# A change to a kernel

A Trainium2 kernel in raw Bass. Each change is traced through the code before it is run; then its result is given, and at the end why.

## The inputs

From the reference program:

~~~python
D_MODEL = 1024
BATCH = 1
SEQ = 512
DEPTH = 1
HG_HEADS = 4
HG_DIM = 128
HG_WIDTH = HG_HEADS * HG_DIM
HG_CHUNK = 64
AT_HEADS = 8
AT_KV_GROUPS = 2
AT_HEAD_DIM = 64
AT_WIDTH = AT_HEADS * AT_HEAD_DIM
AT_KV_WIDTH = AT_KV_GROUPS * AT_HEAD_DIM
Q_LORA = 256
IDX_HEADS = 8
IDX_DIM = 64
TOPK_MAX = 256
Q_BLOCK = 128
REL_BUCKETS = 32
REL_MAX_DIST = 128
D_FF = 4 * D_MODEL
EPS = 1e-6
IN_WIDTHS = (HG_WIDTH, HG_WIDTH, HG_WIDTH, HG_WIDTH,
             Q_LORA, AT_KV_WIDTH, AT_KV_WIDTH,
             IDX_DIM, IDX_HEADS,
             D_MODEL, D_MODEL)
IN_COLS = sum(IN_WIDTHS)
kernel_name = "hybrid_hgrn2_dsa_gated_block"
_drawn_inputs = setup_inputs
def setup_inputs(seed: int = 0) -> dict:
    key = jax.random.key(seed)
    ks = jax.random.split(key, 20)
    f32 = jnp.float32
    def w(k, shape, fan_in):
        return jax.random.normal(k, shape, f32) * (fan_in ** -0.5)
    def gain(k, shape):
        return 1.0 + 0.02 * jax.random.normal(k, shape, f32)
    return {
        "x": jax.random.normal(ks[0], (BATCH, SEQ, D_MODEL), f32),
        "attn_norm_g": gain(ks[1], (DEPTH, D_MODEL)),
        "w_in": w(ks[2], (DEPTH, D_MODEL, IN_COLS), D_MODEL),
        "hgrn_lb_logits": jax.random.normal(ks[3], (DEPTH + 1, HG_WIDTH), f32),
        "hgrn_norm_g": gain(ks[4], (DEPTH, HG_WIDTH)),
        "w_up_hgrn": w(ks[5], (DEPTH, HG_WIDTH, D_MODEL), HG_WIDTH),
        "q_norm_g": gain(ks[6], (DEPTH, Q_LORA)),
        "w_uq": w(ks[7], (DEPTH, Q_LORA, AT_WIDTH), Q_LORA),
        "w_iq": w(ks[8], (DEPTH, Q_LORA, IDX_HEADS * IDX_DIM), Q_LORA),
        "idx_k_norm_g": gain(ks[9], (DEPTH, IDX_DIM)),
        "idx_k_norm_b": 0.02 * jax.random.normal(ks[10], (DEPTH, IDX_DIM), f32),
        "rel_bias": 0.5 * jax.random.normal(ks[11], (REL_BUCKETS, AT_HEADS), f32),
        "w_up_attn": w(ks[12], (DEPTH, AT_WIDTH, D_MODEL), AT_WIDTH),
        "w_o": w(ks[13], (DEPTH, D_MODEL, D_MODEL), D_MODEL),
        "mlp_norm_g": gain(ks[14], (DEPTH, D_MODEL)),
        "w_mlp_in": w(ks[15], (DEPTH, D_MODEL, D_FF), D_MODEL),
        "w_mlp_out": w(ks[16], (DEPTH, D_FF, D_MODEL), D_FF),
        "final_norm_g": gain(ks[17], (D_MODEL,)),
    }
def setup_inputs(seed=0):
    import zlib
    import numpy as np
    out = dict(_drawn_inputs(seed))
    spreads = {}
    factors = {'hgrn_norm_g': 8.0,
     'q_norm_g': 6.429,
     'idx_k_norm_g': 6.682,
     'idx_k_norm_b': 7.197,
     'mlp_norm_g': 3.286,
     'final_norm_g': 2.863}
    for name, (base, spread) in spreads.items():
        noise = np.random.default_rng([zlib.crc32(name.encode()), seed]).standard_normal(out[name].shape)
        drawn = base * np.exp(spread * noise) if base else spread * noise
        out[name] = __import__('jax').numpy.asarray(drawn.astype(out[name].dtype))
    for name, factor in factors.items():
        out[name] = (out[name] * factor).astype(out[name].dtype)
    return out
~~~

## The kernel

This version passes the check below. Parts that the changes do not touch are left out, as marked.

~~~python
from contextlib import ExitStack
import numpy as np
import concourse.bass as bass
from concourse import mybir
F32 = mybir.dt.float32
F32R = mybir.dt.float32r
I32 = mybir.dt.int32
ALU = mybir.AluOpType
ACT = mybir.ActivationFunctionType
AX = mybir.AxisListType
P = 128
T = 512
D = 1024
NT = T // P
# ... lines 15 to 17 left out
C = P
LEVELS = 7
AH, DH = 8, 64
GR = 2
QL = 256
IH = 8
TOPK = 128
# ... lines 25 to 27 left out
NEG = -1.0e30
FILL = -3.0e38
TAKEN = -3.4e38
SLAB = 1024
# ... lines 32 to 38 stand in the diff
FB = 512
NFB = F // FB
PER_FB = 8
NSLAB = NPLAN + NFB * PER_FB
AT_SLAB = {k: n for n, k in reversed(list(enumerate(PLAN)))}
K_IDENT, K_MASK, K_RESET, K_CAUSAL = 0, P, P + LEVELS * 64, P + LEVELS * 64 + T
# ... lines 45 to 52 left out
def build(nc, x, slabs, vecs, consts, onehot, rel_bias, final_g, out):
    with ExitStack() as ctx:
        at = [0]
        base = 16512
        def place(name, off_kb, cols, dt=F32, rows=P):
            return nc.alloc_sbuf_tensor_at(name, [rows, cols], dt, offset=base + int(off_kb * 1024))
# ... lines 59 to 86 left out
        cql = place("cql", 149, 2 * T, F32R)
        kd = place("kd", 88, NT * GR * P)
        ikn = place("ikn", 92, NT * P)
# ... lines 90 to 98 stand in the diff
        hO = place("hO", 113, NT * HGW)
        oah = place("oah", 153, HG * T, F32R)
        oal = place("oal", 161, HG * T, F32R)
        bt = place("bt", 129, AH * WIN)
# ... lines 103 to 106 left out
        et = [place(f"et{i}", 177 + 2 * i, T) for i in range(2)]
# ... lines 108 to 135 left out
        nmx, esum = small[:, 104:136], small[:, 136:168]
# ... lines 137 to 140 left out
        resum = small[:, 224:226]
# ... lines 142 to 148 left out
        bank = [ctx.enter_context(nc.psum_tensor(f"bank{b}", [P, 512], F32)) for b in range(8)]
        scratch = nc.dram_tensor("bias_rows", [AH, BT_LEN], F32).ap()
# ... lines 151 to 153 left out
        full = [sem(f"full{b}") for b in range(8)]
        free = [sem(f"free{b}") for b in range(8)]
        const_in, fg_in, y_in, out_done = sem("const_in"), sem("fg_in"), sem("y_in"), sem("out_done")
        ident_in, vec_in = sem("ident_in"), sem("vec_in")
        x_in = [sem(f"x_in{t}") for t in range(NT)]
        names = ("sq_done rs_done xn_done hTh_done cqn_done kd_done stat_done mv_done ikn_done wix_done "
# ... lines 160 to 166 stand in the diff
        side = {n: [] for n in range(NPLAN)}
        uses = [0] * 8
        def take(b):
            uses[b] += 1
            return b, uses[b] - 1
        tiles = {}
        for n, (kind, j) in enumerate(PLAN):
# ... lines 174 to 180 stand in the diff
                tiles[n] = [None]
            elif kind in ("iq", "uq"):
# ... lines 183 to 192 stand in the diff
                    proj_use[b] += 1
                    r += 1
        for n in range(NPLAN):
# ... lines 196 to 202 stand in the diff
        def nextb():
            b = SIDEB[rot[0] % 4]
            rot[0] += 1
            return take(b)
        n_c0, n_c1, n_hf, n_iq, n_uq = (AT_SLAB[k, 0] for k in ("c0", "c1", "hf", "iq", "uq"))
        n_hq, n_hi, n_hg, n_ga, n_ua, n_gb, n_ub, n_wo = (
            AT_SLAB[k, 0] for k in ("hq", "hi", "hg", "ga", "ua", "gb", "ub", "wo"))
        units = [(i, h) for i in range(NT) for h in range(AH)]
        NU = len(units)
        idx_units = [(i, h) for i in (1, 2, 3) for h in range(IH)]
        rounds = TOPK // 8
        def spread(steps, first, last):
            span = last - first + 1
            for q, s in enumerate(steps):
                side[first + q * span // len(steps)].append(s)
        def file(n, *steps):
            side[n].extend(steps)
        file(n_hf + 2, ("bias_rows",))
        file(n_hq, ("log", 0), ("log", 1))
        file(n_hq + 1, ("log", 2), ("log", 3))
        file(n_hq + 2, ("diff", 0))
        file(n_hq + 3, ("diff", 1))
        n_lv = n_hq + 4
        for l in range(LEVELS):
            file(n_lv + l, ("mul", l))
            if 2 <= l + 1 < LEVELS:
                file(n_lv + l, ("diff", l + 1))
            if l:
                file(n_lv + l, ("put", l - 1))
        L_DIAG = 2
        file(n_lv + L_DIAG, ("diag",))
        file(n_lv + L_DIAG + 1, ("dput",))
        n_de = n_lv + LEVELS
# ... lines 236 to 245 stand in the diff
                file(n_ch + c, ("kT", c))
# ... lines 247 to 267 stand in the diff
        top_at, n_top = {}, 0
# ... lines 269 to 279 stand in the diff
                    for i in s[1]:
                        top_at[i, s[2]] = n_top
                        n_top += 1
        N_TOP = n_top
        mlp_bank = [(b, PRO + proj_use[b] if b < 4 else uses[b]) for b in range(8)]
        assert len({PRO + v for v in proj_use}) == 1
        MLP_K = [4, 0, 5, 6, 7, 1, 2, 3]
        MB = PRO + proj_use[0] + 1
        MB2 = [uses[4 + t] + 1 for t in range(NT)]
        by_count, seen = {}, 0
        for n, (kind, j) in enumerate(PLAN):
            if kind in ("c0", "hi", "hg", "wo") and j % 4 != 3:
# ... lines 292 to 294 left out
        def used_up(n):
            if n in by_count:
                return slab_used, by_count[n]
            b, u = c1_bank if tiles[n] == "side" else tiles[n][-1]
            return full[b], u + 1
# ... lines 300 to 365 left out
        ob3 = ob[:, :].rearrange("p (t c) -> p t c", t=NT)
# ... lines 367 to 376 left out
        def _(sp):
# ... lines 378 to 397 left out
            for n in range(SLOTS, NPLAN):
                load(n)
                if n == n_hf + 8:
                    for b, u in BK["bias_rows",]:
                        sp.wait_ge(free[b], u + 1)
                    sp.dma_start(scratch, rbias[:, :]).then_inc(S["scr_done"], 16)
            sp.wait_ge(S["mxl_done"], KD_)
# ... lines 405 to 408 left out
            sp.wait_ge(full[b], u + 1)
# ... lines 410 to 417 left out
            for q, (t, c) in enumerate(parts_out):
                sp.wait_ge(S["fin_done"], q + 1)
# ... lines 420 to 422 left out
        def _(pool):
# ... lines 424 to 428 left out
            def rsqrt_mean(dst, src, n, width):
                chain(pool.tensor_scalar(dst, src, 1.0 / width, EPS, ALU.mult, ALU.add))
                return pool.tensor_tensor(dst, dst, mhalf[:, 0:n], ALU.pow)
            chain(pool.memset(mhalf, -0.5))
            pool.memset(hA[:, :], 0.0).then_inc(S["a_zero"], 1)
            for t in range(NT):
# ... lines 435 to 446 stand in the diff
                if s[0] == "index":
                    _, u, i, h = s
                    if h == IH - 1:
                        pool.wait_ge(S["acc_done"], u + 1)
# ... lines 451 to 457 left out
                if s[0] == "attn" and s[1] < NU:
                    u = s[1]
                    i, h = units[u]
                    if u == 0:
                        b, n_ = BK["flip", AH // 2 - 1][0]
                        pool.wait_ge(free[b], n_ + 1)
                        b, n_ = BK["out", NT - 1][0]
                        pool.wait_ge(full[b], n_ + 1)
# ... lines 466 to 480 left out
            pool.wait_ge(full[b], u + 1)
# ... lines 482 to 485 left out
            pool.tensor_tensor(r2y, rsy, rsy, ALU.mult).then_inc(S["ry_done"], 1)
# ... lines 487 to 492 left out
        def _(act):
            def hi(n):
# ... lines 495 to 499 left out
            def wait_full(bu):
                act.wait_ge(full[bu[0]], bu[1] + 1)
# ... lines 502 to 512 left out
            for k in range(KD_):
                act.wait_ge(full[k], 1)
# ... lines 515 to 523 left out
            def evict(n):
# ... lines 525 to 534 left out
                if kind == "c1":
                    b, u = c1_bank
                    wait_full(c1_bank)
                    act.activation(ikT[:, :], bank[b][0:DH + IH, :], ACT.Copy).then_inc(free[b], 1)
                if kind == "hf":
                    b, u = tiles[n][0]
                    wait_full((b, u))
                    act.activation(hF[:, j * T:(j + 1) * T], bank[b][:, :], ACT.Sigmoid).then_inc(free[b], 1)
                if kind in ("iq", "uq"):
# ... lines 544 to 551 stand in the diff
                                           scale=scale).then_inc(S[signal], 1)
                if kind == "hq":
                    b, u = tiles[n][0]
                    wait_full((b, u))
                    act.activation(hQ[:, j * T:(j + 1) * T], bank[b][:, :], ACT.Copy).then_inc(free[b], 1)
                if kind == "hi" and j == 3:
                    for t, (b, u) in enumerate(tiles[n]):
                        wait_full((b, u))
                        act.activation(hV3[:, t, :], bank[b][:, :], ACT.Copy).then_inc(free[b], 1)
                if kind == "hg" and j == 3:
                    for t, (b, u) in enumerate(tiles[n]):
                        wait_full((b, u))
                        act.activation(hSG3[:, t, :], bank[b][:, :], ACT.Tanh, scale=0.5).then_inc(S["th_done"], 1)
                if kind == "ga":
                    b, u = tiles[n][0]
                    wait_full((b, u))
                    if j == 0:
                        act.wait_ge(S["acc_done"], len(idx_units))
                        act.wait_ge(S["scr_done"], 16)
# ... lines 571 to 575 left out
                if kind == "ub":
                    for q, (b, u) in enumerate(tiles[n]):
                        m = 2 * j + q
                        act.wait_ge(S["mix_done"], m + 1)
                        act.activation(mxh3[:, m, :], tha3[:, m, :], ACT.Copy).then_inc(S["mxh_done"], 1)
                    if j == 3:
                        act.dma_start(y3[:, :, :], x.rearrange("b (t p) d -> p (b t) d", p=P)).then_inc(y_in, 16)
            def do_side(s):
                k = s[0]
                if k == "ikT":
                    b, u = BK[s][0]
                    wait_full((b, u))
                    act.activation(iks[:, :], bank[b][:, 0:NT * (DH + IH)], ACT.Copy).then_inc(free[b], 1)
                if k == "cqT":
                    for q in range(2):
                        copy_out(cqh3[:, q, :], BK[s][q], "cqh_done", scale=vec[:, V_Q + q:V_Q + q + 1])
                if k == "kdT":
# ... lines 593 to 598 left out
                    act.activation(ikh[:, :], ikd[:, :], ACT.Copy).then_inc(S["ikh_done"], 1)
                if k == "index":
                    _, u, i, h = s
# ... lines 602 to 608 stand in the diff
                                   scale=DH ** -0.5).then_inc(free[b], 1)
                if k == "log":
                    j = s[1]
# ... lines 612 to 639 left out
                if k == "bt":
                    wait_full(BK["out", NT - 1][0])
                    act.wait_ge(S["scr_done"], 16)
                    src = bass.AP(tensor=scratch.tensor, offset=0, ap=[[1, P], [BT_LEN, AH], [1, WIN]])
# ... lines 644 to 655 left out
                if k == "attn":
                    u = s[1]
                    bq, btp, bv = BK[s]
                    if btp is not None:
                        v = u - 2
# ... lines 661 to 667 stand in the diff
                        i, h = units[u]
                        act.wait_ge(free[bq[0]], bq[1] + 1)
                        w = W_of(i)
                        act.activation(tt[u % 3][:, 0:w], tt[u % 3][:, 0:w], ACT.Exp, scale=-1.0,
                                       bias=nmx[:, u:u + 1], accum_out=esum[:, u:u + 1]).then_inc(S["e_done"], 1)
                if k == "obT":
                    for q in range(4):
                        copy_out(obh3[:, q, :], BK[s][q], "obh_done")
# ... lines 676 to 681 left out
            for n in range(NPLAN):
                hi(n + AHEAD)
                if n in EARLY:
                    evict(n)
                for s in side[n]:
                    do_side(s)
                if n not in EARLY:
# ... lines 689 to 705 left out
            def relu(m, it):
                act.wait_ge(full[m], in_use(m, it) + 1)
                act.activation(rt[m % 2][:, :], bank[m][:, :], ACT.Relu).then_inc(free[m], 1)
                act.wait_ge(free[m], in_use(m, it) + 1)
                act.activation(hv3[:, m, :], rt[m % 2][:, :], ACT.Square).then_inc(S["hv_done"], 1)
# ... lines 711 to 713 left out
            def block_(it):
                act.wait_ge(full[7], it + MB2[3])
# ... lines 716 to 770 left out
        def _(dve):
            def lo(n):
                s = n % SLOTS
                dve.wait_ge(hi_done, n + 1)
                dve.tensor_tensor(wlo[s][:, :], raw[s][:, :], whi[s][:, :].bitcast(F32),
                                  ALU.subtract).then_inc(lo_done, 1)
            def wait_full(bu):
                dve.wait_ge(full[bu[0]], bu[1] + 1)
            for t in range(NT):
                dve.wait_ge(S["rs_done"], t + 1)
                dve.tensor_scalar(xs3[:, t, :], xs3[:, t, :], rsx[:, t:t + 1], None,
                                  ALU.mult).then_inc(S["xn_done"], 1)
            lo(0)
            dve.wait_ge(vec_in, 16)
            dve.tensor_tensor(lbd, vec[:, V_LB0:V_LB0 + 4], vec[:, V_LB1:V_LB1 + 4],
                              ALU.subtract).then_inc(S["lbd_done"], 1)
            dve.tensor_scalar(ghg, vec[:, V_HG:V_HG + 4], 0.5, None, ALU.mult).then_inc(S["ghg_done"], 1)
            def lo_scaled(dst, bu, scale, hi_ap, hi_sem, val):
                dve.wait_ge(S[hi_sem], val)
                dve.scalar_tensor_tensor(out=dst, in0=bank[bu[0]][:, :], scalar=scale, in1=hi_ap.bitcast(F32),
                                         op0=ALU.mult, op1=ALU.subtract).then_inc(free[bu[0]], 1)
# ... lines 792 to 795 left out
            dve.tensor_scalar(oml, lb, -1.0, 1.0, ALU.mult, ALU.add).then_inc(S["lb_done"], 1)
            lo(2)
            def evict(n):
                kind, j = PLAN[n]
                if kind == "hf":
# ... lines 801 to 804 left out
                    dve.tensor_scalar(f, f, oml[:, j:j + 1], lb[:, j:j + 1], ALU.mult, ALU.add).then_inc(S["f_done"], 1)
                    dve.wait_ge(S["f_done"], j + 1)
                    dve.tensor_scalar(k, f, -1.0, 1.0, ALU.mult, ALU.add).then_inc(S["k_done"], 1)
# ... lines 808 to 817 stand in the diff
                            ins = dve.scalar_tensor_tensor(out=dst[h][rows_lo(h), :], in0=bank[b][rows_hi(h), 0:w],
                                                           scalar=scale, in1=dst[h][rows_hi(h), :].bitcast(F32),
                                                           op0=ALU.mult, op1=ALU.subtract)
                        ins.then_inc(free[b], 1)
                if kind == "hg" and j == 3:
                    for t, (b, u) in enumerate(tiles[n]):
                        dve.wait_ge(S["th_done"], t + 1)
                        dve.scalar_tensor_tensor(out=hSG3[:, t, :], in0=hSG3[:, t, :], scalar=1.0, in1=bank[b][:, :],
                                                 op0=ALU.add, op1=ALU.mult).then_inc(free[b], 1)
                if kind == "ua":
                    for q, (b, u) in enumerate(tiles[n]):
                        m = 2 * j + q
                        wait_full((b, u))
                        gb, gu = tiles[n_ga + m][0]
                        dve.wait_ge(free[gb], gu + 1)
                        dve.scalar_tensor_tensor(out=tha3[:, m, :], in0=tha3[:, m, :], scalar=1.0, in1=bank[b][:, :],
                                                 op0=ALU.add, op1=ALU.mult).then_inc(free[b], 1)
                if kind == "ub":
                    for q, (b, u) in enumerate(tiles[n]):
# ... lines 837 to 840 left out
                        dve.scalar_tensor_tensor(out=thb3[:, m, :], in0=thb3[:, m, :], scalar=1.0, in1=bank[b][:, :],
                                                 op0=ALU.add, op1=ALU.mult).then_inc(free[b], 1)
                    for q, (b, u) in enumerate(tiles[n]):
                        m = 2 * j + q
                        dve.wait_ge(free[b], u + 1)
                        dve.tensor_tensor(tha3[:, m, :], tha3[:, m, :], thb3[:, m, :], ALU.add).then_inc(S["mix_done"], 1)
                    for q in range(2):
                        m = 2 * j + q
                        dve.wait_ge(S["mxh_done"], m + 1)
                        dve.tensor_tensor(mxl3[:, m, :], tha3[:, m, :], mxh3[:, m, :].bitcast(F32),
                                          ALU.subtract).then_inc(S["mxl_done"], 1)
                if kind == "wo" and j % 4 == 3:
# ... lines 853 to 855 left out
                    for t, (b, u) in enumerate(tiles[n]):
                        wait_full((b, u))
                        yy = y3[:, t, half * 512:(half + 1) * 512]
                        dve.scalar_tensor_tensor(out=yy, in0=bank[b][:, :], scalar=0.5, in1=yy,
                                                 op0=ALU.mult, op1=ALU.add).then_inc(free[b], 1)
            def do_side(s):
                k = s[0]
                if k == "bias_rows":
# ... lines 864 to 874 stand in the diff
                                      IH ** -0.5, None, ALU.mult).then_inc(S["wix_done"], 1)
                    for t in range(NT):
                        dve.bn_stats(bst[:, 6 * t:6 * t + 6], iks3[:, t, 0:DH]).then_inc(S["stat_done"], 1)
# ... lines 878 to 881 left out
                    for t in range(NT):
                        dve.tensor_scalar(ikn4[:, t], iks3[:, t, 0:DH].unsqueeze(1).to_broadcast([P, 2, DH]),
                                          mv[:, 2 * t:2 * t + 1], rik[:, t:t + 1], ALU.subtract,
                                          ALU.mult).then_inc(S["ikn_done"], 1)
                if k == "cqT":
                    for q in range(2):
                        lo_scaled(cql3[:, q, :], BK[s][q], vec[:, V_Q + q:V_Q + q + 1], cqh3[:, q, :], "cqh_done", q + 1)
                if k == "kdT":
                    for g in range(GR):
                        b, u = BK[s][g]
                        dve.wait_ge(S["kdh_done"], g + 1)
                        dve.tensor_tensor(kdl3[:, g, :], bank[b][:, :], kdh3[:, g, :].bitcast(F32),
                                          ALU.subtract).then_inc(free[b], 1)
                    b, u = BK[s][2]
# ... lines 896 to 901 stand in the diff
                    dve.wait_ge(free[b], n_ + 1)
                    w = wix[:, i * IH + h:i * IH + h + 1]
                    r_ = rel[u % 2][:, 0:W_of(i)]
                    if h == 0:
                        dve.tensor_scalar(sc_of(i), r_, w, None, ALU.mult).then_inc(S["acc_done"], 1)
                    else:
                        dve.wait_ge(S["acc_done"], u)
                        dve.scalar_tensor_tensor(out=sc_of(i), in0=r_, scalar=w, in1=sc_of(i), op0=ALU.mult,
                                                 op1=ALU.add).then_inc(S["acc_done"], 1)
                if k == "top":
                    _, tiles_, r_ = s
                    for i in tiles_:
                        if r_ == 0:
                            dve.wait_ge(S["causal_done"], i)
                        else:
                            dve.wait_ge(S["rep_done"], top_at[i, r_ - 1] + 1)
                        dve.max(mx8[:, 8 * (i - 1):8 * i], sc_of(i)).then_inc(S["max_done"], 1)
                    for i in tiles_:
                        dve.wait_ge(S["max_done"], top_at[i, r_] + 1)
                        dve.match_replace(sc_of(i), mx8[:, 8 * (i - 1):8 * i], sc_of(i), TAKEN).then_inc(S["rep_done"], 1)
                if k == "mask":
# ... lines 923 to 925 left out
                    else:
                        dve.wait_ge(S["rep_done"], top_at[i, rounds - 1] + 1)
                        dve.tensor_scalar(sc_of(i), sc_of(i), (FILL + TAKEN) / 2, NEG, ALU.is_gt,
                                          ALU.mult).then_inc(S["am_done"], 1)
                if k == "log":
# ... lines 931 to 934 left out
                    dve.tensor_tensor_scan(f, reset, f, 0.0, ALU.mult, ALU.add).then_inc(S["scan_done"], 1)
                if k == "diff":
                    l = s[1]
                    B, H = 2 << l, 1 << l
# ... lines 939 to 944 left out
                    dve.tensor_tensor(xx[:, :, H:B], f[:, :, H:B], mid, ALU.subtract).then_inc(S["diff_done"], 1)
                    dve.tensor_tensor(xx[:, :, 0:H], mid, f[:, :, 0:H], ALU.subtract).then_inc(S["diff_done"], 1)
                if k == "mul":
                    l = s[1]
                    B, H = 2 << l, 1 << l
# ... lines 950 to 959 left out
                if k == "put":
                    l = s[1]
                    B, H = 2 << l, 1 << l
                    if l == 0:
                        dve.wait_ge(S["a_zero"], 1)
                    mask = cst[:, K_MASK + 64 * l:K_MASK + 64 * l + 64].rearrange("p (n h) -> p n h", h=H)
                    mask = mask.unsqueeze(1).to_broadcast([P, 8, C // B, H]).bitcast(I32)
# ... lines 967 to 975 left out
                if k == "dput":
                    mask = ident.unsqueeze(1).to_broadcast([P, 4, C]).bitcast(I32)
# ... lines 978 to 983 left out
                if k == "decay_k":
                    wait_full(BK["mul", LEVELS - 2][1])
                    dve.tensor_tensor(hX[1][:, :].rearrange("p (u t) -> p u t", t=C),
                                      hf_u[:, :, C - 1:C].to_broadcast([P, 16, C]), hf_u[:, :, :],
                                      ALU.subtract).then_inc(S["d1_done"], 1)
                if k == "use_k":
# ... lines 990 to 992 left out
                    dve.tensor_tensor(hK[:, :], hK[:, :], hX[1][:, :], ALU.mult).then_inc(S["kk_done"], 1)
                if k == "use_q":
                    dve.wait_ge(S["d0_done"], 1)
                    dve.tensor_tensor(hQ[:, :], hQ[:, :], hX[0][:, :], ALU.mult).then_inc(S["qd_done"], 1)
                if k == "state":
# ... lines 998 to 1000 left out
                    for h in range(HG):
# ... lines 1002 to 1005 left out
                        else:
                            b, u = BK["out", c][0]
                            dve.wait_ge(full[b], u + 1)
# ... lines 1009 to 1012 left out
                if k == "on":
                    c = s[1]
                    dve.wait_ge(S["ro_done"], c + 1)
                    b, u = tiles[n_hg + 3][c]
                    dve.wait_ge(free[b], u + 1)
                    for h in range(HG):
                        o = hO3[:, c, h * P:(h + 1) * P]
                        dve.scalar_tensor_tensor(out=o, in0=o, scalar=rso[:, 4 * c + h:4 * c + h + 1],
                                                 in1=hSG3[:, c, h * P:(h + 1) * P], op0=ALU.mult,
                                                 op1=ALU.mult).then_inc(S["on_done"], 1)
# ... lines 1023 to 1025 left out
                if k == "attn":
                    u = s[1]
                    bq, btp, bv = BK[s]
                    if u < NU:
                        i, h = units[u]
                        w = W_of(i)
                        wait_full(bq)
                        dve.wait_ge(S["bm_done"], u + 1)
                        if u >= 3:
# ... lines 1035 to 1051 stand in the diff
                        dve.wait_ge(S["obh_done"], q + 1)
                        dve.tensor_tensor(obl3[:, q, :], bank[b][:, :], obh3[:, q, :].bitcast(F32),
                                          ALU.subtract).then_inc(free[b], 1)
            for n in range(NPLAN):
                first = [s for s in side[n] if s[0] in ("mul", "put")]
# ... lines 1057 to 1059 left out
                if n in EARLY:
                    evict(n)
                for s in side[n]:
                    if s not in first:
                        do_side(s)
                if n not in EARLY:
                    evict(n)
            for q, k in enumerate(MLP_K):
                lo_scaled(hTl3[:, k, :], mlp_bank[k], vec[:, V_MLP + k:V_MLP + k + 1], hTh3[:, k, :], "hTh_done",
                          KD_ + q + 1)
            def final(t):
                dve.wait_ge(S["rf_done"], t + 1)
                for c in OUT_PARTS[t]:
                    dve.scalar_tensor_tensor(out=ys3[:, t, c], in0=y3[:, t, c], scalar=rsf[:, t:t + 1], in1=fg[:, c],
                                             op0=ALU.mult, op1=ALU.mult).then_inc(S["fin_done"], 1)
            def lo_op(q, src, it):
                s = (NPLAN + q) % SLOTS
                dve.wait_ge(hi_done, it * WPB + (NPLAN + q + 1))
                dve.tensor_tensor(wlo[s][:, :], src[:, :], whi[s][:, :].bitcast(F32), ALU.subtract).then_inc(lo_done, 1)
# ... lines 1079 to 1082 left out
            def w_sum(out_, a_, b_, after, it):
                if after:
                    dve.wait_ge(S["wt_done"], it * 4 + after)
                dve.tensor_tensor(out_[:, :], a_[:, :], b_[:, :], ALU.subtract).then_inc(S["wt_done"], 1)
            def arrived(k, it):
                dve.wait_ge(br_in[k], it * 16 + 16)
            def s_sum(out_, a_, b_, op, it, hv_count=0, after=0):
                if hv_count:
                    dve.wait_ge(S["hv_done"], it * 4 + hv_count)
# ... lines 1092 to 1094 left out
            def a_lo(k, it):
                dve.wait_ge(S["ah_done"], it * 7 + (k + 1))
                dve.tensor_tensor(two(al[k]), a_src[k], two(ah[k]).bitcast(F32), ALU.subtract).then_inc(S["al_done"], 1)
# ... lines 1098 to 1206 left out
        def _(pe):
            def wait_free(bu):
                if bu[1]:
                    pe.wait_ge(free[bu[0]], bu[1])
# ... lines 1211 to 1284 left out
            def do_side(s):
# ... lines 1286 to 1309 left out
                if k == "index":
                    _, u, i, h = s
                    b, n_ = BK[s][0]
                    if u == 0:
# ... lines 1314 to 1316 left out
                        pe.wait_ge(S["ikl_done"], 1)
# ... lines 1318 to 1320 left out
                    pe.matmul(bank[b][:, 0:W_of(i)], q_, ikl[:, 0:W_of(i)], start=False, stop=True).then_inc(full[b], 1)
                if k == "mul":
                    l = s[1]
                    B, H = 2 << l, 1 << l
                    pe.wait_ge(S["xm_done"], 2 * (l + 1))
                    xu = hX[l % 2][:, :].rearrange("p (u t) -> p u t", t=C)
                    for q, bu in enumerate(BK[s]):
# ... lines 1328 to 1333 left out
                        ins.then_inc(full[bu[0]], 1)
                if k == "diag":
                    for q, bu in enumerate(BK[s]):
# ... lines 1337 to 1341 left out
                        ins.then_inc(full[bu[0]], 1)
                if k == "kT":
                    c = s[1]
                    if c == 0:
                        pe.wait_ge(S["kk_done"], 1)
                    transposes(BK[s][0], [hk_u[:, h * NT + c, :] for h in range(HG)])
                if k == "state":
                    c = s[1]
                    bs = BK[s][0]
# ... lines 1351 to 1357 stand in the diff
                        ins = pe.matmul(bank[bs[0]][:, h * P:(h + 1) * P], hKT[:, h * P:(h + 1) * P],
                                        hV3[:, c, h * P:(h + 1) * P], start=True, stop=True)
                    ins.then_inc(full[bs[0]], 1)
                if k == "out":
# ... lines 1362 to 1377 left out
                    ins.then_inc(full[bo[0]], 1)
# ... lines 1379 to 1382 left out
                if k == "flip":
# ... lines 1384 to 1387 left out
                    pe.matmul(bank[b][:, :], flip, bt[:, 512 * h:512 * h + 512], start=True, stop=True).then_inc(full[b], 1)
                if k == "attn":
                    u = s[1]
                    bq, btp, bv = BK[s]
                    if u < NU:
                        i, h = units[u]
                        if u == 0:
                            for q in range(4):
                                b_, u_ = tiles[n_uq][q]
                                pe.wait_ge(free[b_], u_ + 1)
                            for q in range(GR):
                                b_, u_ = BK["kdT",][q]
# ... lines 1400 to 1403 left out
                        pe.matmul(bank[bq[0]][:, 0:w], q_, kdl3[:, h // 4, 0:w], start=False,
                                  stop=True).then_inc(full[bq[0]], 1)
                    if btp is not None:
                        v = u - 2
                        i, h = units[v]
                        pe.wait_ge(S["e_done"], v + 1)
                        transposes(btp, [tt[v % 3][:, q * P:(q + 1) * P] for q in range(i + 1)])
                    if bv is not None:
                        v = u - 3
# ... lines 1413 to 1425 stand in the diff
                        transposes(BK[s][q], [ob3[:, t, q * P:(q + 1) * P] for t in range(NT)])
            for n in range(NPLAN):
                mms(n)
                for s in side[n]:
# ... lines 1430 to 1432 left out
            for t in range(NT):
                b, u = tiles[n_wo + 7][t]
                pe.wait_ge(free[b], u + 1)
                for k in MLP_K[0:5]:
                    ins = pe.transpose(bank[k][:, t * P:(t + 1) * P], y3[:, t, k * P:(k + 1) * P], ident)
                    if t == NT - 1:
                        ins.then_inc(full[k], 1)
            for k in MLP_K[5:8]:
                transposes(mlp_bank[k], [y3[:, t, k * P:(k + 1) * P] for t in range(NT)])
            def hidden(m, it):
# ... lines 1443 to 1451 left out
                ins.then_inc(full[m], 1)
            def block_(it, begin=False, end=False):
                for m in range(4):
                    hidden(m, it)
                for p in range(len(PRODUCTS)):
# ... lines 1457 to 1461 left out
                    for q in range(2):
# ... lines 1463 to 1471 left out
                        ins.then_inc(full[b], 1)
# ... lines 1473 to 1517 left out
def kernel(x, attn_norm_g, w_in, hgrn_lb_logits, hgrn_norm_g, w_up_hgrn, q_norm_g, w_uq, w_iq, idx_k_norm_g,
# ... lines 1519 to 1531 left out
    uq, iq = np.asarray(w_uq)[0], np.asarray(w_iq)[0]
# ... lines 1533 to 1536 left out
    for kind, j in PLAN:
        if kind in by_token:
            parts.append(wi[2 * P * j:2 * P * (j + 1), by_token[kind]:by_token[kind] + 512])
        elif kind in by_feature:
# ... lines 1541 to 1543 left out
        elif kind in ("iq", "uq"):
            parts.append(iq if kind == "iq" else uq)
        elif kind in ("ua", "ub"):
# ... lines 1547 to 1568 left out
~~~

## The check

Each version is built for the chip and then run in the instruction-level simulator with its race detector on. The run must end, and the outputs must be finite and agree with the reference within bounds. A version can fail by a data race, a semaphore race, a deadlock, NaN or inf, wrong values, a read of memory that it has not written, or a refusal by the build. The simulator fills memory that was never written with NaN and refuses most reads of bytes that still belong to an earlier tile.

## Change 1, to the kernel above

~~~diff
--- before.py
+++ after.py
@@ -32,7 +32,7 @@
 SLOTS = 4
 AHEAD = 3
 PLAN = ([("hf", j) for j in range(4)] + [("hq", j) for j in range(4)] + [("c0", j) for j in range(4)]
-        + [("c1", 0)] + [("hi", j) for j in range(4)] + [("iq", 0)]
+        + [("c1", 0)] + [("hi", 0), ("hi", 1), ("iq", 0), ("hi", 2), ("hi", 3)]
         + [("hg", j) for j in range(4)] + [("uq", 0)] + [("ga", j) for j in range(8)] + [("ua", j) for j in range(4)]
         + [("gb", j) for j in range(8)] + [("ub", j) for j in range(4)] + [("wo", j) for j in range(8)])
 NPLAN = len(PLAN)
@@ -90,9 +90,9 @@
         iqs = place("iqs", 181, IH * TI, F32R)
         ikl = place("ikl", 193, T, F32R)
         ikT = place("ikT", 191, T, rows=DH + IH)
-        rel = [place(f"rel{i}", 161 + 2 * i, T) for i in range(2)]
-        ikd = place("ikd", 165, T)
-        ikh = place("ikh", 167, T, F32R)
+        rel = [place("rel0", 195, T), place("rel1", 92, T)]
+        ikd = place("ikd", 197.5, T)
+        ikh = place("ikh", 94, T, F32R)
         rbias = place("rbias", 195, BT_LEN, rows=AH)
         oneh = place("oneh", 197.5, BT_LEN, rows=BUCKETS)
         rb = place("rb", 200, AH, rows=BUCKETS)
@@ -160,7 +160,7 @@
                  "cqh_done acc_done causal_done max_done rep_done am_done lbd_done lbs_done lb_done ghg_done "
                  "f_done k_done ln_done scan_done th_done diff_done ex_done xm_done a_zero d0_done d1_done "
                  "e1_done qd_done kk_done ro_done on_done oah_done scr_done bt_in bm_done e_done "
-                 "rsum_done obh_done mix_done mxh_done mxl_done hv_done hh_done hl_done fin_done rq_done "
+                 "rsum_done pv_done ob_done obh_done mix_done mxh_done mxl_done hv_done hh_done hl_done fin_done rq_done "
                  "rik_done ry_done rf_done pool_step acc_zero wt_done s_done ah_done al_done ymix_done mix_step iqh_done aqh_done kdh_done ikh_done ikl_done")
         S = {n: sem(n) for n in names.split()}
         SQ_X, SQ_CQ, SQ_HG, SQ_Y, SQ_F = 0, NT, 2 * NT, 2 * NT + 4 * HG, 3 * NT + 4 * HG
@@ -174,7 +174,7 @@
             if kind in ("c0", "hi", "hg") and j == 0 or kind == "wo" and j % 4 == 0:
                 tiles[n] = [None] * NT
             elif kind in ("c0", "hi", "hg", "wo"):
-                tiles[n] = n - 1 if isinstance(tiles[n - 1], list) else tiles[n - 1]
+                tiles[n] = AT_SLAB[kind, j - j % 4]
             elif kind == "c1":
                 tiles[n] = "side"
             elif kind in ("hf", "hq", "ga", "gb"):
@@ -183,10 +183,11 @@
                 tiles[n] = [None] * 4
             else:
                 tiles[n] = [None] * 2
+        n_iq = AT_SLAB["iq", 0]
         r = 0
         proj_use = [0] * 4
         for n in range(NPLAN):
-            if isinstance(tiles[n], list):
+            if isinstance(tiles[n], list) and n != n_iq:
                 for q in range(len(tiles[n])):
                     b = r % 4
                     tiles[n][q] = (b, proj_use[b])
@@ -196,7 +197,7 @@
             if isinstance(tiles[n], int):
                 tiles[n] = tiles[tiles[n]]
         PRO = 1
-        tiles = {n: v if v == "side" else [(b, u + PRO) for b, u in v] for n, v in tiles.items()}
+        tiles = {n: v if v == "side" or n == n_iq else [(b, u + PRO) for b, u in v] for n, v in tiles.items()}
         uses[4:8] = [PRO] * 4
         SIDEB = [4, 5, 6, 7]
         rot = [0]
@@ -236,10 +237,10 @@
         file(n_de - 1, ("decay_k",))
         file(n_de, ("put", LEVELS - 1), ("use_k",), ("decay_q",))
         file(n_de + 1, ("use_q",))
-        file(n_hi, ("ikT",))
-        file(n_hi + 1, ("prep",))
-        file(n_hi + 2, ("cqT",))
-        file(n_hi + 3, ("kdT",))
+        file(n_c1, ("prep_q",))
+        file(n_hi, ("ikT",), ("cqT",))
+        file(n_hi + 1, ("prep_k",))
+        file(n_iq, ("kdT",))
         n_ch = n_hi + 4
         for c in range(NT):
             if c < NT - 1:
@@ -247,21 +248,20 @@
             if c < NT - 1:
                 file(n_ch + c + 1, ("state", c))
             file(n_ch + c + 1, ("out", c))
-        spread([("index", u, i, h) for u, (i, h) in enumerate(idx_units)], n_hg, n_uq)
+        spread([("index", u, i, h) for u, (i, h) in enumerate(idx_units)], n_iq + 2, n_hg + 3)
         file(max(n_hg + 3, n_ch + NT), ("bt", ))
         file(n_ga, *[("on", c) for c in range(NT)])
         spread([("flip", h) for h in range(AH // 2)], n_ga + 2, n_ga + 4)
         file(n_ga + 4, ("oaT",))
         spread([("attn", u) for u in range(NU + 3)], n_ga + 5, n_gb + 5)
-        spread([("top", (1,), r_) for r_ in range(rounds)], n_hg + 2, n_ga + 1)
-        spread([("top", (2,), r_) for r_ in range(rounds)], n_ga, n_ga + 6)
-        file(n_ga, ("mask", 0))
-        file(n_ga + 2, ("mask", 1))
-        file(n_ga + 7, ("mask", 2))
-        spread([("top", (3,), r_) for r_ in range(rounds)], n_ga + 5, n_gb - 1)
-        file(n_gb, ("mask", 3))
+        spread([("top", (1,), r_) for r_ in range(rounds)], n_hg + 1, n_uq)
+        spread([("top", (2,), r_) for r_ in range(rounds)], n_hg + 3, n_ga + 3)
+        file(n_ga, ("mask", 0), ("mask", 1))
+        file(n_ga + 4, ("mask", 2))
+        spread([("top", (3,), r_) for r_ in range(rounds)], n_ga + 2, n_ga + 8)
+        file(n_ga + 9, ("mask", 3))
         file(n_gb + 6, ("obT",))
-        EARLY = (n_hi + 3, n_iq, n_uq, n_hg + 3)
+        EARLY = (AT_SLAB["hi", 3], n_iq, n_uq, n_hg + 3)
         need = {"bias_rows": 1, "ikT": 1, "cqT": 2, "kdT": 3, "index": 1, "mul": 2, "diag": 4, "kT": 1, "out": 1, "state": 1,
                 "oaT": 4, "flip": 1, "obT": 4}
         BK = {}
@@ -269,11 +269,15 @@
         for n in range(NPLAN):
             if n == n_c1:
                 c1_bank = nextb()
+            if n == n_iq:
+                tiles[n] = [nextb() for _ in range(4)]
             for s in side[n]:
                 if s[0] == "attn":
                     u = s[1]
+                    if u == 3:
+                        pv_bank = take(7)
                     BK[s] = (take(4 + u % 2) if u < NU else None, take(6) if 2 <= u <= NU + 1 else None,
-                             take(7) if u >= 3 else None)
+                             pv_bank if u >= 3 else None)
                 elif s[0] in need:
                     BK[s] = [nextb() for _ in range(need[s[0]])]
                 elif s[0] == "top":
@@ -435,12 +439,13 @@
                 pool.wait_ge(S["sq_done"], SQ_X + t + 1)
                 rsqrt_mean(rsx[:, t:t + 1], ssx[:, t:t + 1], 1, D).then_inc(S["rs_done"], 1)
             def do_side(s):
-                if s[0] == "prep":
+                if s[0] == "prep_q":
                     pool.wait_ge(S["sq_done"], SQ_CQ + NT)
                     rsqrt_mean(rsq, ssq, NT, QL).then_inc(S["rq_done"], 1)
                     for g in range(GR):
                         src = c03[:, :, QL + DH * g:QL + DH * g + DH].unsqueeze(2).to_broadcast([P, NT, 2, DH])
                         pool.tensor_copy(kd5[:, :, g], src).then_inc(S["kd_done"], 1)
+                if s[0] == "prep_k":
                     pool.wait_ge(S["mv_done"], NT)
                     mv3 = mv.rearrange("p (t c) -> p t c", c=2)
                     rsqrt_mean(rik, mv3[:, :, 1], NT, 1).then_inc(S["rik_done"], 1)
@@ -544,8 +549,10 @@
                     dst, w, scale, signal = ((iqs_h, TI, 1.0, "iqh_done") if kind == "iq" else
                                              (aqs_h, T, DH ** -0.5, "aqh_done"))
                     if kind == "uq":
-                        wait_full(BK["out", NT - 1][0])
+                        act.wait_ge(S["acc_done"], len(idx_units))
                     for q, (b, u) in enumerate(tiles[n]):
+                        if kind == "uq" and q == 2:
+                            wait_full(BK["out", NT - 1][0])
                         wait_full((b, u))
                         for h in (2 * q, 2 * q + 1):
                             act.activation(dst[h][rows_hi(h), :], bank[b][rows_hi(h), 0:w], ACT.Copy,
@@ -602,7 +609,7 @@
                     b, n_ = BK[s][0]
                     wait_full((b, n_))
                     if u == 0:
-                        act.wait_ge(S["kk_done"], 1)
+                        act.wait_ge(S["scr_done"], 16)
                     if u >= 2:
                         act.wait_ge(S["acc_done"], u - 1)
                     act.activation(rel[u % 2][:, 0:W_of(i)], bank[b][:, 0:W_of(i)], ACT.Relu,
@@ -661,7 +668,7 @@
                         i, h = units[v]
                         wait_full(btp)
                         if v >= 2:
-                            wait_full(BK["attn", v + 1][2])
+                            act.wait_ge(S["pv_done"], v - 1)
                         act.activation(et[v % 2][:, 0:W_of(i)], bank[6][:, 0:W_of(i)],
                                        ACT.Copy).then_inc(free[6], 1)
                     if u < NU:
@@ -808,10 +815,6 @@
                 if kind in ("iq", "uq"):
                     dst, w, scale, hi_sem = ((iqs_h, TI, 1.0, "iqh_done") if kind == "iq" else
                                              (aqs_h, T, DH ** -0.5, "aqh_done"))
-                    if kind == "iq":
-                        dve.wait_ge(S["ikh_done"], 1)
-                        dve.tensor_tensor(ikl[:, :], ikd[:, :], ikh[:, :].bitcast(F32),
-                                          ALU.subtract).then_inc(S["ikl_done"], 1)
                     for q, (b, u) in enumerate(tiles[n]):
                         dve.wait_ge(S[hi_sem], 2 * q + 2)
                         for h in (2 * q, 2 * q + 1):
@@ -864,11 +867,12 @@
                     b, u = BK[s][0]
                     wait_full((b, u))
                     dve.tensor_copy(rbias[:, :], bank[b][0:AH, 0:BT_LEN]).then_inc(free[b], 1)
-                if k == "prep":
+                if k == "prep_q":
                     dve.wait_ge(S["rq_done"], 1)
                     for t in range(NT):
                         q = c03[:, t, 0:QL]
                         dve.tensor_scalar(q, q, rsq[:, t:t + 1], None, ALU.mult).then_inc(S["cqn_done"], 1)
+                if k == "prep_k":
                     b, u = BK["ikT",][0]
                     dve.wait_ge(free[b], u + 1)
                     dve.tensor_scalar(wix.rearrange("p (t h) -> p t h", t=NT), iks3[:, :, DH:DH + IH],
@@ -896,6 +900,8 @@
                     wait_full((b, u))
                     dve.tensor_scalar(ikd[:, :], bank[b][:, :], vec[:, V_IKG:V_IKG + 1], vec[:, V_IKB:V_IKB + 1],
                                       ALU.mult, ALU.add).then_inc(free[b], 1)
+                    dve.wait_ge(S["ikh_done"], 1)
+                    dve.tensor_tensor(ikl[:, :], ikd[:, :], ikh[:, :].bitcast(F32), ALU.subtract).then_inc(S["ikl_done"], 1)
                 if k == "index":
                     _, u, i, h = s
                     b, n_ = BK[s][0]
@@ -1035,17 +1041,20 @@
                             wait_full(BK["attn", u - 1][1])
                         dve.tensor_tensor_reduce(tt[u % 3][:, 0:w], bank[bq[0]][:, 0:w], bm[u % 2][:, 0:w], -1.0,
                                                  3.4e38, ALU.add, ALU.min, nmx[:, u:u + 1]).then_inc(free[bq[0]], 1)
-                    if bv is not None:
-                        v = u - 3
-                        i, h = units[v]
-                        dve.wait_ge(S["e_done"], v + 1)
-                        if v >= 2:
-                            dve.wait_ge(free[7], BK["attn", v + 1][2][1] + 1)
-                        dve.reciprocal(resum[:, v % 2:v % 2 + 1], esum[:, v:v + 1]).then_inc(S["rsum_done"], 1)
-                        wait_full(bv)
-                        dve.wait_ge(S["rsum_done"], v + 1)
-                        dve.tensor_scalar(ob3[:, i, h * DH:(h + 1) * DH], bank[7][:, 0:DH], resum[:, v % 2:v % 2 + 1],
-                                          None, ALU.mult).then_inc(free[7], 1)
+                    if bv is not None and units[u - 3][1] == AH - 1:
+                        i = units[u - 3][0]
+                        e_ = esum[:, AH * i:AH * i + AH]
+                        dve.wait_ge(S["e_done"], AH * (i + 1))
+                        dve.reciprocal(e_, e_).then_inc(S["rsum_done"], 1)
+                        if i < NT - 1:
+                            dve.wait_ge(S["pv_done"], AH * (i + 1))
+                        else:
+                            wait_full(bv)
+                        dve.wait_ge(S["rsum_done"], i + 1)
+                        dve.tensor_tensor(ob3[:, i, :].rearrange("p (h d) -> p h d", h=AH),
+                                          bank[7][:, :].rearrange("p (h d) -> p h d", h=AH),
+                                          e_.unsqueeze(2).to_broadcast([P, AH, DH]),
+                                          ALU.mult).then_inc(S["ob_done"] if i < NT - 1 else free[7], 1)
                 if k == "obT":
                     for q in range(4):
                         b, u = BK[s][q]
@@ -1351,7 +1360,7 @@
                     b, u = BK["kT", c][0]
                     pe.wait_ge(free[b], u + 1)
                     if c == 0:
-                        for b, u in tiles[n_hi + 3]:
+                        for b, u in tiles[AT_SLAB["hi", 3]]:
                             pe.wait_ge(free[b], u + 1)
                     wait_free(bs)
                     for h in range(HG):
@@ -1413,13 +1422,16 @@
                         i, h = units[v]
                         b6 = BK["attn", v + 2][1]
                         pe.wait_ge(free[6], b6[1] + 1)
-                        wait_free(bv)
+                        if v == 0:
+                            wait_free(bv)
+                        elif h == 0:
+                            pe.wait_ge(S["ob_done"], i)
                         g = h // 4
                         for q in range(i + 1):
-                            ins = pe.matmul(bank[7][:, 0:DH], et[v % 2][:, q * P:(q + 1) * P],
+                            ins = pe.matmul(bank[7][:, h * DH:(h + 1) * DH], et[v % 2][:, q * P:(q + 1) * P],
                                             c03[:, q, QL + GR * DH + g * DH:QL + GR * DH + (g + 1) * DH],
                                             start=q == 0, stop=q == i)
-                        ins.then_inc(full[7], 1)
+                        ins.then_inc(S["pv_done"] if v < NU - 1 else full[7], 1)
                 if k == "obT":
                     pe.wait_ge(free[7], BK["attn", NU + 2][2][1] + 1)
                     for q in range(4):
~~~

### Trace

1. The hunks in order.
- PLAN puts `("iq", 0)` between `hi 1` and `hi 2`.
- `rel`, `ikd` and `ikh` move to offsets 195, 92, 197.5 and 94.
- Semaphores `pv_done` and `ob_done` are added.
- `tiles` for c0/hi/hg/wo point at `AT_SLAB[kind, j - j % 4]`; iq leaves banks 0-3 and takes four side banks through `nextb()`.
- `prep` splits into `prep_q` (n_c1) and `prep_k` (n_hi + 1); `cqT` moves to n_hi and `kdT` to n_iq.
- The index, top and mask steps are filed earlier, and EARLY names hi 3 by `AT_SLAB`.
- The attn value product takes one use of bank 7, with 64 columns per head.
- Pool splits prep. ACT changes waits at uq, index and attn.
- DVE moves `ikl` into kdT and normalises eight heads at once.
- PE uses `AT_SLAB["hi", 3]` and the new bank 7 waits.

2. Slab numbers: hf 0-3, hq 4-7, c0 8-11, c1 12, hi0 13, hi1 14, iq 15, hi2 16, hi3 17, hg 18-21, uq 22, ga 23-30. `n_lv = n_hq + 4` is 8, so level l sits on slab 8 + l: mul 5 on 13 and mul 6 on 14. `n_de` is 15, `n_ch` is 17.

3. Does iq break hi's accumulation or the bank count? hi keeps banks 0-3 while iq uses banks 4-7. Taking four tiles away leaves `r` a multiple of four, so `assert len({PRO + v for v in proj_use}) == 1` still holds. The int entries resolve to hi0's list. Closed.

4. `rel0` at 195 lies over `rbias`, which the scratch DMA reads. ACT's `act.wait_ge(S["scr_done"], 16)` at u = 0 closes it. `ikd` at 197.5 lies over `oneh`. DVE waited for the bias_rows bank to be full before copying `rbias`, so PE has finished with `oneh`. `rel1` at 92 lies over `ikn`. PE transposes `ikn` before any index matmul, and ACT waits on the index bank being full. The other owners of 94-96 are in left-out lines; the printed uq wait, `act.wait_ge(S["acc_done"], len(idx_units))`, covers later use by the index operands.

5. Bank 7 in attn: v = 0 waits for the earlier use to be free, and v = 8 waits `ob_done` >= 1. DVE reads for i = 0 after `pv_done` >= 8. Head 31 raises `full[7]` instead of `pv_done`, and DVE's last multiply raises `free[7]` once, matching the single `take(7)`. `start=q == 0` clears written-bits of the whole bank, but each earlier head's group is complete and its data stays, as the Trainium skill says on PSUM. For et, ACT at v waits `pv_done` >= v - 1, which means product v - 2 has finished; at v = 31 that is 30 of 31 counts. The in-place reciprocal waits `e_done` >= 8(i + 1), and its reader waits `rsum_done` >= i + 1. Closed.

6. Top and mask timing: the 24 index units spread over slabs 17-21 as 5, 5, 5, 5, 4. Tile 1 (u 0-7) ends on slab 18 and its top starts on 19. Tile 2 (u 8-15) ends on slab 20 and starts on 21. Tile 3 ends on 21 and starts on 25. Mask 3 on slab 32 precedes attn u = 24 on slab 36. No late producer here.

7. Side banks after the refiling: do the steps of one slab now need a bank that is released only later? Rotation over 4, 5, 6, 7 by `nextb()`:
- slab 2: bias_rows 4
- slab 8: mul 0 on 5, 6
- slab 9: mul 1 on 7, 4
- slab 10: mul 2 on 5, 6; diag on 7, 4, 5, 6
- slab 11: mul 3 on 7, 4
- slab 12: c1_bank 5; mul 4 on 6, 7
- slab 13: mul 5 on 4, 5; ikT on 6; cqT on 7, 4

That makes 16 takes before slab 13. Slab 13 then takes 2 + 1 + 2 = 5 banks out of four, so cqT's second tile shares bank 4 with mul 5's first, wherever the rotation starts.

8. When does mul 5 release bank 4? Its consumer is `put 5`; `if l: file(n_lv + l, ("put", l - 1))` puts it on slab 14. The bodies of `put` and `transposes` are partly left out. Every printed consumer of a side bank raises `free` at its read, and `kT`, which calls `transposes` with no wait of its own, shows that the wait for a free bank belongs inside that helper.

9. What does each engine need on slab 13? `cqT` is filed there after mul 5.
- PE: mul 5 fills banks 4 and 5, then ikT, then cqT q = 0 on bank 7. Bank 7 was mul 4's, released by put 4, which DVE runs first on slab 13. Then cqT q = 1 needs bank 4 free, which is put 5.
- ACT: `copy_out(cqh3[:, q, :], BK[s][q], "cqh_done", ...)` for q = 1 needs PE's fill of bank 4.
- DVE: `first` holds only `side[n]`'s mul and put, here mul 5 and put 4. Then `do_side(("cqT",))` calls `lo_scaled(..., "cqh_done", q + 1)`, so q = 1 does `dve.wait_ge(S["cqh_done"], 2)`.

DVE reaches put 5 on slab 14 only after that wait. The ring is DVE on `cqh_done` 2, ACT on `full[4]`, PE on `free[4]`, and DVE's own put 5.

10. Could something break the ring? Diag on slab 10 also wraps onto mul 2's banks 5 and 6, but its DVE consumer `dput` is on slab 11, where put 2 runs first as a member of `first`. PE stalls there and DVE passes. Formerly slab 13 took only mul 5 and ikT, three banks, and cqT came two slabs later, after put 5. Here the DVE consumer stands on the same slab as PE's blocked producer. Pool never touches PSUM, and ACT's printed steps do not release mul banks. `decay_k` waits for mul 5 to be full and releases nothing. Engine queues run in order, and VectorE is strict FIFO in the Trainium skill's TensorE page, so put 5 cannot overtake the wait.

11. Remaining place: iq on slab 15 takes 7, 4, 5, 6, with 5 and 6 held by mul 6. Put 6 is in `first` on slab 15, so that wrap would resolve by itself if the run got there.

12. The new memory placements and the bank 7 handshake are ordered as printed. The refiling of cqT onto slab 13 makes a four-link ring over bank 4 that arises on every schedule and comes before any later effect. The forecast is a stop with DVE, ACT and PE waiting on one another; the one reserve is the left-out release in put.

Verdict before the run: it deadlocks (chance of passing: 6 in 100).

### Result

The version deadlocked.

~~~text
DeadlockException: Deadlock detected!
simulate(): machine quiescent with 48 timeline(s) still parked — deadlock:
  core 0 I-1661: parked on SemWait { wait: SyncWait { sync_type: semaphore, id: 147, ant_name: Some("cqh_done"), wait_mode: sem_ge_imm, wait_value: Some(2), wait_reg: None }, receive_overhead_ns: 7 }
  core 0 I-207: parked on SemWait { wait: SyncWait { sync_type: semaphore, id: 109, ant_name: Some("lo_done"), wait_mode: sem_ge_imm, wait_value: Some(18), wait_reg: None }, receive_overhead_ns: 0 }
  core 0 I-3217: parked on SemWait { wait: SyncWait { sync_type: semaphore, id: 123, ant_name: Some("free4"), wait_mode: sem_ge_imm, wait_value: Some(6), wait_reg: None }, receive_overhead_ns: 29 }
[cut]
~~~

## Trying a fix

Step 9 found this ring: `cqh_done` >= 2 is DVE's wait for cqT's second tile, and `free4` >= 6 is PE's wait for mul 5's release of bank 4. Moving cqT to slab 14 puts it behind put 5 and still ahead of iq on slab 15.

~~~diff
--- before.py
+++ after.py
@@ -239,6 +239,6 @@
         file(n_de + 1, ("use_q",))
         file(n_c1, ("prep_q",))
-        file(n_hi, ("ikT",), ("cqT",))
-        file(n_hi + 1, ("prep_k",))
+        file(n_hi, ("ikT",))
+        file(n_hi + 1, ("prep_k",), ("cqT",))
         file(n_iq, ("kdT",))
         n_ch = n_hi + 4
~~~

Slab 14 gives mul 6 banks 7 and 4 and cqT banks 5 and 6; put 4, put 5 and ACT's ikT step release them without needing cqT. On slab 15 iq takes 7, 4, 5, 6, with put 6 ahead of its early evict. The rotation afterwards is unchanged. The risk is a left-out wait or a left-out owner of iq's or ikh's bytes that the first deadlock hid. Chance of passing: 72 in 100.

The patched version passed the check.

The run bears out the cure: with cqT on slab 14 no wait for its banks depends on cqT, and the rest of change 1 passes with it. It gives up one slab of cqT's advance, which still stands a slab earlier than before the change, ahead of iq. That put 4, put 5 and put 6 release the mul banks rests on left-out lines. The patched version was not run on a chip.

## Why change 1 failed

The rule comes from the code: a side bank is refilled only after its last reader releases it, and each engine runs its steps slab by slab in filed order, with DVE taking a slab's mul and put first. A step may therefore draw a bank whose release comes later only if the engine that releases it does not first have to pass a wait that needs that step, directly or through other engines. Before the change cqT stood one slab after put 5. On a chip the same semaphore waits would hang (not run).

The trace in hindsight. The forecast was right, by the true cause; steps 7 to 9 decided it. One sentence of step 8 is false, without effect on the forecast: not every printed consumer of a side bank raises `free` at its read, for ACT's reads of iq's banks raise `iqh_done` and DVE's later read raises `free`. Step 1 also overstates one move, again without effect: mask 0 stays on `n_ga`, and only masks 1 to 3 are filed earlier. Steps 8 and 9 rested on left-out bodies of `put`, `transposes` and `copy_out`; the parked wait on `free4` settles that the bank is waited for before cqT's fill. It agrees with put 5 as the missing release, step 12's reserve, though the body of `put` is not printed. The failing run stopped before the bank 7 handshake of step 5 and the index work whose placements step 4 weighs; the patched version keeps both. Its pass supports them in the simulator only.

To carry over. When steps that draw from a rotating set of banks are filed into another slab, recount the draws from the moved step on. Wherever a step draws a bank that an earlier step still holds, on the same slab or an earlier one, check that the release on the consuming engine does not stand behind a wait that needs the second step.
